# A change to a kernel

A Trainium2 kernel in raw Bass. Each change is traced through the code before it is run; then its result is given, and at the end why.

## The inputs

From the reference program:

~~~python
D_MODEL = 2048
BATCH = 1
SEQ = 256
DEPTH = 2
N_MIXERS = 2
EPS = 1e-6
CHUNK = 128
GMLP_WIDTH = D_MODEL
GMLP_GROUP = 128
GMLP_GROUPS = GMLP_WIDTH // GMLP_GROUP
HEAD_DIM = 128
HEADS_PER_GROUP = D_MODEL // 256
DILATION_CONFIGS = ((128, 1), (512, 4), (2048, 16))
N_DIL = len(DILATION_CONFIGS)
ATTN_WIDTH = HEADS_PER_GROUP * HEAD_DIM
QKV_WIDTH = 3 * N_DIL * ATTN_WIDTH
ROT_DIM = HEAD_DIM // 4
ROPE_THETA = 500000.0
FFN_DIM = 5632
CONV_WIDTH = 3
kernel_name = "hybrid_gmlp_dilated_attn_convffn"
_drawn_inputs = setup_inputs
def setup_inputs(seed: int = 0) -> dict:
    key = jax.random.key(seed)
    ks = jax.random.split(key, 24)
    n_a = (DEPTH + 1) // 2
    n_b = DEPTH // 2
    f32 = jnp.float32
    def dense(k, shape, fan_in):
        return jax.random.normal(k, shape, f32) * (fan_in ** -0.5)
    def gain(k, shape):
        return 1.0 + 0.02 * jax.random.normal(k, shape, f32)
    return {
        "x": jax.random.normal(ks[0], (BATCH, SEQ, D_MODEL), f32),
        "a_ln": gain(ks[1], (n_a, D_MODEL)),
        "a_w_in": dense(ks[2], (n_a, D_MODEL, 2 * GMLP_WIDTH), D_MODEL),
        "a_sgu_ln_g": gain(ks[3], (n_a, GMLP_WIDTH)),
        "a_sgu_ln_b": 0.02 * jax.random.normal(ks[4], (n_a, GMLP_WIDTH), f32),
        "a_w_s": dense(ks[5], (n_a, GMLP_GROUPS, CHUNK, CHUNK), CHUNK),
        "a_b_s": gain(ks[6], (n_a, GMLP_GROUPS, CHUNK)),
        "a_w_out": dense(ks[7], (n_a, GMLP_WIDTH, D_MODEL), GMLP_WIDTH),
        "b_ln": gain(ks[8], (n_b, D_MODEL)),
        "b_w_qkv": dense(ks[9], (n_b, D_MODEL, QKV_WIDTH), D_MODEL),
        "b_w_o": dense(ks[10], (n_b, ATTN_WIDTH, D_MODEL), ATTN_WIDTH),
        "ffn_ln": gain(ks[11], (DEPTH, D_MODEL)),
        "ffn_w_gate": dense(ks[12], (DEPTH, D_MODEL, FFN_DIM), D_MODEL),
        "ffn_w_up": dense(ks[13], (DEPTH, D_MODEL, FFN_DIM), D_MODEL),
        "ffn_conv_w": dense(ks[14], (DEPTH, CONV_WIDTH, FFN_DIM), CONV_WIDTH),
        "ffn_conv_b": 0.02 * jax.random.normal(ks[15], (DEPTH, FFN_DIM), f32),
        "ffn_w_down": dense(ks[16], (DEPTH, FFN_DIM, D_MODEL), FFN_DIM),
        "final_ln": gain(ks[17], (D_MODEL,)),
    }
def setup_inputs(seed=0):
    import zlib
    import numpy as np
    out = dict(_drawn_inputs(seed))
    spreads = {}
    factors = {'a_ln': 3.035,
     'a_sgu_ln_g': 7.091,
     'a_sgu_ln_b': 6.998,
     'a_b_s': 4.583,
     'b_ln': 8.0,
     'ffn_ln': 3.277,
     'ffn_conv_b': 4.669,
     'final_ln': 2.82}
    for name, (base, spread) in spreads.items():
        noise = np.random.default_rng([zlib.crc32(name.encode()), seed]).standard_normal(out[name].shape)
        drawn = base * np.exp(spread * noise) if base else spread * noise
        out[name] = __import__('jax').numpy.asarray(drawn.astype(out[name].dtype))
    for name, factor in factors.items():
        out[name] = (out[name] * factor).astype(out[name].dtype)
    return out
~~~

## The kernel

This version passes the check below. Parts that the changes do not touch are left out, as marked.

~~~python
from contextlib import ExitStack
import numpy as np
import concourse.bass as bass
from concourse import mybir
F32 = mybir.dt.float32
F32R = mybir.dt.float32r
BF16 = mybir.dt.bfloat16
ACT = mybir.ActivationFunctionType
ALU = mybir.AluOpType
AX_X = mybir.AxisListType.X
P = 128
S = 256
D = 2048
KT = D // P
FFN = 5632
FB = FFN // P
HEADS = 8
GROUPS = 3
E = 128
CHUNK = 128
EPS = 1e-6
ROT = E // 4
# ... lines 23 to 26 left out
UT = 8
# ... lines 28 to 31 left out
U_U = U_V + KT * KT // UT
# ... lines 33 to 35 left out
U_QKV = U_D0 + KT * FB // UT
V_TILES = 4
V_BLOCKS = HEADS * GROUPS // V_TILES
V_UNITS = V_TILES * KT // UT
HEAD_UNITS = 2 * GROUPS * KT // UT
U_HEADS = U_QKV + (V_BLOCKS - 1) * V_UNITS
U_VLAST = U_HEADS + HEADS * HEAD_UNITS
U_WO = U_VLAST + V_UNITS
U_F1 = U_WO + KT * HEADS // UT
# ... lines 45 to 51 left out
HEAD_PAIRS = GROUPS
P_WO = P_QKV + HEADS * HEAD_PAIRS
# ... lines 54 to 61 left out
COLS = 4 * P
BLOCKS = D // COLS
# ... lines 64 to 70 left out
SKEW = 32
LINE = 256
# ... lines 73 to 75 left out
FIRST_KT = UT // 2
# ... lines 77 to 96 left out
Q0 = S + (GROUPS - 1) * P
SC = 2 * Q0
# ... lines 99 to 102 left out
def trunk(nc, w_stream, x_t, gain_d, vecs_d, ln_row, ws_t, bs_row, mask_d, rope_d, fin_row, out):
    with ExitStack() as ctx:
        def sb(name, shape, dt=F32):
            return ctx.enter_context(nc.sbuf_tensor(name, shape, dt))
        def sem(name):
            return ctx.enter_context(nc.semaphore(name))
# ... lines 109 to 111 left out
        w_hi = [sb(f"w_hi{i}", [P, UC + LINE // 4], F32R) for i in range(RING)]
        w_lo = [sb(f"w_lo{i}", [P, UC + LINE // 4], F32R) for i in range(RING)]
# ... lines 114 to 116 left out
        arena_bytes = FB * row + LINE
        sb("moving", [P, (KT + FB) * 2 * S + (SKEW + LINE) // 4])
# ... lines 119 to 148 left out
        fin_rinv = sb("fin_rinv", [P, 2])
        def place(name, at, shape, dt=F32):
            assert at + int(np.prod(shape[1:])) * 4 <= arena_bytes
            return nc.alloc_sbuf_tensor_at(name, shape, dt, offset=arena_at + at)
        hid = place("hid", LINE - SKEW, [P, FB, 2 * S], F32R)
        BLK = S * 4
        V = place("V", 0, [P, 2, D])
        U = place("U", KT * BLK, [P, KT, S])
        GX = place("GX", 2 * KT * BLK, [P, KT, 2 * S], F32R)
        at = 4 * KT * BLK
        WS = place("WS", at, [P, KT, P])
        BS = place("BS", at + 8 * BLK, [P, KT, P])
        v_junk = place("v_junk", 2 * KT * BLK, [P, D // 2])
        ln_gain = place("ln_gain", 3 * KT * BLK, [P, D])
        ln_bias = place("ln_bias", 3 * KT * BLK + D * 4, [P, D])
        warm_r = place("warm_r", 2 * KT * BLK, [P, 2 * S], F32R)
        warm_b = place("warm_b", 2 * KT * BLK + 2 * BLK, [P, 2 * S], BF16)
        OX = place("OX", 0, [P, HEADS, 2 * S], F32R)
        at = HEADS * 2 * BLK
        QK = [place(f"QK{i}", at + i * 6 * BLK, [P, GROUPS, 2, S]) for i in range(2)]
        at += 12 * BLK
        VA = place("VA", at, [P, 2, HEADS * GROUPS * E])
        at += 2 * HEADS * GROUPS * E * 4
        swap = place("swap", at, [P, 2, S])
# ... lines 173 to 179 stand in the diff
                    for i in range(2)] + [place("down_tok2", at - 4 * SC * 4, [P, 2, COLS])]
# ... lines 181 to 186 stand in the diff
        acc = [ctx.enter_context(nc.psum_tensor(f"acc{i}", [P, 2, 2 * S], F32)) for i in range(2)]
        sc_ps = ctx.enter_context(nc.psum_tensor("sc_ps", [P, 3, 512], F32))
        sc_flat = sc_ps[:, :, :].rearrange("p b c -> p (b c)")
        misc = ctx.enter_context(nc.psum_tensor("misc", [P, 512], F32))
        v_acc = [acc[0], acc[1], sc_ps, acc[1]]
        mix_ps = [sc_ps[:, 2, 0:S], misc[:, 0:S]]
        out_ps = [sc_ps[:, 2, 0:S], misc[:, 0:S]]
        score_parts = ((0, Q0, 0), (Q0, SC, Q0))
        turned = [sc_ps[:, 0, :], sc_ps[:, 1, :], sc_ps[:, 2, :], misc[:, :]]
        raw_landed = [sem(f"raw_landed{i}") for i in range(RING)]
        raw_half = [sem(f"raw_half{i}") for i in range(HALVED)]
        hi_half = sem("hi_half")
# ... lines 199 to 207 left out
        out_written = sem("out_written")
# ... lines 209 to 243 left out
        gx_hi = sem("gx_hi")
        gx_ready = sem("gx_ready")
        tap2 = sem("tap2")
        tap1 = sem("tap1")
        tap0 = sem("tap0")
        silued = sem("silued")
        hid_made = sem("hid_made")
        hid_hi = sem("hid_hi")
        hid_ready = sem("hid_ready")
        swapped = sem("swapped")
        rope_sin = sem("rope_sin")
# ... lines 255 to 260 stand in the diff
        maxed = sem("maxed")
        exped = sem("exped")
        rsum_inv = sem("rsum_inv")
        normed = sem("normed")
        p_turned = sem("p_turned")
        pt_ready = sem("pt_ready")
        attended = sem("attended")
        o_hi = sem("o_hi")
        o_ready = sem("o_ready")
        down_copied = sem("down_copied")
        down_turned = sem("down_turned")
        h_to_turn = sem("h_to_turn")
# ... lines 273 to 282 left out
        y_out_dve = [sem(f"y_out_dve{t}") for t in range(2)]
        y_out_act = [sem(f"y_out_act{t}") for t in range(2)]
# ... lines 285 to 289 left out
            return ap.rearrange("p (a b) -> p a b", a=4)
        def vec(c):
            return vecs[:, c:c + 1]
        def placed(tiles, slot, u, a=0, b=UC):
            at = SKEW // 4 if u < U_U or U_QKV <= u < U_HEADS or U_VLAST <= u < U_WO else 0
            return tiles[slot][:, at + a:at + b]
        def by_chunk(ap):
            return ap.rearrange("p g (n t) -> p g n t", n=2)
        def mixed_of(g):
            return V[:, :, P * g:P * (g + 1)]
        def mixed_pair(j):
            return V[:, :, 2 * P * j:2 * P * (j + 1)].rearrange("p n (g t) -> p g n t", g=2)
# ... lines 302 to 307 stand in the diff
        @block.sync
        def _(sp):
            def load(u, q, slot):
                sp.dma_start(raw[slot][:, :], w_stream[u, :, :]).then_inc(raw_landed[slot], 16)
            def load_x(i):
                sp.dma_start(h[:, 2 * i:2 * i + 2, :], x_t[:, 2 * i:2 * i + 2, :]).then_inc(x_landed[i], 16)
            for u in range(RING):
                if u in X_UNITS:
                    load_x(X_UNITS.index(u))
                if u < HALVED:
                    sp.dma_start(raw[u][:, 0:UC // 2], w_stream[u, :, 0:UC // 2]).then_inc(raw_half[u], 16)
                    sp.dma_start(raw[u][:, UC // 2:UC], w_stream[u, :, UC // 2:UC]).then_inc(raw_landed[u], 16)
                else:
                    load(u, 0, u)
            for u in range(RING, OPENING):
                if u in X_UNITS:
                    load_x(X_UNITS.index(u))
                sp.wait_ge(lo_ready, u + 1 - RING)
                load(u, u // RING, u % RING)
            sp.dma_start(vecs[:, :], vecs_d).then_inc(vecs_landed, 16)
            with sp.Fori(OPENING // RING, UNITS // RING) as q:
# ... lines 329 to 347 stand in the diff
            nc.gpsimd.memset(eps[:, :], EPS).then_inc(cleared, 1)
            nc.gpsimd.memset(gu[:, :, 0:2], 0.0).then_inc(cleared, 1)
            nc.gpsimd.memset(ident[:, :], 0.0).then_inc(cleared, 1)
            pool.wait_ge(cleared, 4)
            nc.gpsimd.affine_select(out=ident[:, :], in_=ident[:, :], compare_op=ALU.not_equal, fill=1.0,
                                    base=0, pattern=[[-1, P]], channel_multiplier=1).then_inc(ident_set, 1)
            def norm_sums(n, pairs):
                pool.wait_ge(ms_ready, n)
                nc.gpsimd.memset(ssum[:, :], 0.0).then_inc(ss_clear, 1)
                pool.wait_ge(ss_clear, n + 1)
                with pool.Fori(0, pairs) as i:
                    pool.wait_ge(squared, pairs * (n - 1) + 1 + i)
# ... lines 360 to 376 left out
            for j in range(KT // 2 - 1):
                pool.wait_ge(gelued, P_U + j + 1)
                pool.wait_ge(mix_ready, 2 * j + 2)
                nc.gpsimd.tensor_tensor(by_chunk(U[:, 2 * j:2 * j + 2, :]), by_chunk(U[:, 2 * j:2 * j + 2, :]),
                                        mixed_pair(j), ALU.mult).then_inc(gated, 1)
# ... lines 382 to 391 left out
        def _(act):
            def split_step(first, s, rounds=0):
# ... lines 394 to 397 left out
                nc.scalar.activation(placed(w_hi, slot, c), raw[slot][:, :], ACT.Copy).then_inc(hi_ready, 1)
            def settled():
                act.wait_ge(vecs_landed, 16)
            def high_copy(pair, s, done):
                act.wait_ge(units_done, done)
                nc.scalar.activation(hc[:, :, :], acc[s][:, :, 0:S], ACT.Copy).then_inc(hcopied, 1)
            def square_pair(n, pr):
                nc.scalar.activation(sq[:, :, :], h[:, pair_of(pr), :], ACT.Square).then_inc(squared, 1)
            def norm_pair(n, pr):
                wait_pos(act, ss_added, NORM_PAIRS * n + pr)
                settled()
                for b in range(2):
# ... lines 410 to 412 left out
                    nc.scalar.activation(to, source, ACT.Copy,
# ... lines 414 to 419 left out
            def v_evac(c, t):
                act.wait_ge(units_done, U_V + V_DONE[c])
                act.wait_ge(tok_rinv_ready, 1)
                nc.scalar.activation(V[:, t, COLS * c:COLS * (c + 1)], v_acc[c][:, t, :], ACT.Gelu_apprx_tanh,
                                     scale=tok_rinv[:, t:t + 1], accum_out=v_rows[:, t, c:c + 1]).then_inc(v_gelued, 1)
            def v_square(n):
                t, half = n // 2, n % 2
                act.wait_ge(v_shift_ready, 1)
                wait_pos(act, v_squared, n)
                nc.scalar.activation(v_junk[:, :], V[:, t, D // 2 * half:D // 2 * (half + 1)], ACT.Square,
                                     bias=v_shift[:, t:t + 1], accum_out=v_squares[:, t, half:half + 1])\
# ... lines 431 to 442 left out
            def down_copy(c):
# ... lines 444 to 446 left out
                for t in range(2):
                    nc.scalar.activation(down_of(c)[:, t, :], acc[c % 2][:, t, :], ACT.Copy).then_inc(down_copied, 1)
            def h_turn(n):
# ... lines 450 to 452 left out
                nc.scalar.activation(h[:, 2 * n:2 * n + 2, :].rearrange("p a b -> p (a b)"), turned[n % 4], ACT.Copy)\
# ... lines 454 to 460 left out
            def y_out(t):
                act.wait_ge(y_biased, 1)
                act.wait_ge(y_squared, 2 * BLOCKS - 1 + t)
                nc.scalar.activation(fin_std[:, t:t + 1], y_rows[:, t, BLOCKS - 1:BLOCKS], ACT.Sqrt,
                                     bias=y_bias[:, t:t + 1], scale=1.0 / D).then_inc(fin_rms[t], 1)
                act.wait_ge(fin_rinv_ready[t], 1)
                for c in (1, 2):
                    at = Z[:, t, COLS * c:COLS * (c + 1)]
                    nc.scalar.activation(at, at, ACT.Copy, scale=fin_rinv[:, t:t + 1]).then_inc(y_out_act[t], 1)
            def ffn_evac(layer, pair, j, stage, s, done):
# ... lines 471 to 484 left out
                if stage == 3:
                    act.wait_ge(hid_made, f + 1)
                    settled()
                    nc.scalar.activation(hid[:, j, 0:S], hidden[:, :], ACT.Copy).then_inc(hid_hi, 1)
# ... lines 489 to 532 left out
            nc.scalar.activation(std[:, 0:1], eps[:, :], ACT.Copy).then_inc(rms_ready, 1)
            act.wait_ge(gain_landed, 16)
            def x_high(kt):
                act.wait_ge(x_landed[kt // 2], 16)
                nc.scalar.activation(X[:, kt, 0:S], h[:, kt, :], ACT.Copy, scale=gain[:, kt:kt + 1]).then_inc(x_hi, 1)
# ... lines 538 to 541 left out
            for u in range(HALVED):
                act.wait_ge(raw_half[u], 16)
                nc.scalar.activation(placed(w_hi, u, u, 0, UC // 2), raw[u][:, 0:UC // 2], ACT.Copy).then_inc(hi_half, 1)
# ... lines 545 to 547 left out
                nc.scalar.activation(placed(w_hi, u, u, UC // 2, UC), raw[u][:, UC // 2:UC], ACT.Copy).then_inc(hi_ready, 1)
# ... lines 549 to 570 left out
            for k in range(4, KT * KT // UT + 4):
# ... lines 572 to 576 left out
                if k == 8:
                    act.wait_ge(v_var_ready, 1)
                    act.wait_ge(cleared, 4)
                    nc.scalar.activation(v_std[:, :], v_var[:, :], ACT.Sqrt, bias=eps[:, :], scale=1.0 / D)\
                        .then_inc(v_std_ready, 1)
                for jg in range(NORM_PAIRS):
                    if k == gx_step(jg):
                        act.wait_ge(gated, jg + 1)
                        act.wait_ge(v_normed, 2 * BLOCKS)
                        nc.scalar.activation(GX[:, pair_of(jg), 0:S], U[:, pair_of(jg), :], ACT.Copy).then_inc(gx_hi, 1)
# ... lines 587 to 597 left out
            def va_evac(b, done):
                act.wait_ge(units_done, done)
                act.wait_ge(tok_rinv_ready, 2)
                nc.scalar.activation(VA[:, 0, COLS * b:COLS * (b + 1)], acc[b % 2][:, 0, :], ACT.Copy,
                                     scale=tok_rinv[:, 0:1]).then_inc(va_ready[0], 1)
            def evac(h_, m, stage):
                pair, par = P_QKV + HEAD_PAIRS * h_ + m, h_ % 2
                if stage == 0:
                    act.wait_ge(units_done, U_HEADS + HEAD_UNITS * h_ + 4 * (m + 1))
                    act.wait_ge(pair_summed, pair)
                    nc.scalar.activation(hc[:, :, :], acc[(pair - P_QKV + 1) % 2][:, :, 0:S], ACT.Copy).then_inc(hcopied, 1)
                if stage == 1:
                    gi = GROUPS * h_ + m
                    act.wait_ge(pair_taken, pair + 1 - ADDED_QKV)
                    act.wait_ge(swap_clear, 1)
                    wait_pos(act, roped, gi)
                    nc.scalar.activation(swap[0:HALF, :, :], QK[par][2 * HALF:3 * HALF, m, :, :], ACT.Copy)\
# ... lines 615 to 620 stand in the diff
                    nc.scalar.activation(sm[:, a:b], sm[:, a:b], ACT.Exp, bias=nmax[:, t:t + 1],
# ... lines 622 to 629 stand in the diff
                nc.scalar.activation(by_parity(OX[:, h_, 0:S]), parities(out_ps[h_ % 2]), ACT.Copy).then_inc(o_hi, 1)
            def head_step(h_, t):
                last = h_ - 1
                if last >= 0:
                    if t in (0, 1):
                        evac(last, GROUPS - 1, t)
                    if t == 0 and 0 < last < HEADS - 1:
                        head_out(last - 1)
                    if t == 4:
                        softmax_exp(last)
                    if t == (8 if h_ < HEADS else 7):
# ... lines 641 to 646 stand in the diff
                    rms(2)
                    nc.scalar.activation(tok_std[:, :], misc[:, S:S + 2], ACT.Sqrt, bias=eps[:, :]).then_inc(tok_rms, 1)
                if s == V_UNITS + 1 or s > V_UNITS and s % V_UNITS == 0:
                    va_evac(s // V_UNITS - 1, U_QKV + s // V_UNITS * V_UNITS)
            for h_ in range(HEADS):
                for t in range(HEAD_UNITS):
                    split_step(U_HEADS + HEAD_UNITS * h_, t)
                    if h_ == 0 and t == 0:
                        va_evac(V_BLOCKS - 2, U_HEADS)
                    head_step(h_, t)
            for t in range(V_UNITS):
                split_step(U_VLAST, t)
# ... lines 659 to 664 stand in the diff
            head_out(last)
            with act.Fori(0, 4) as i:
                for s in range(2, 6):
                    c = s // 2 - 1
                    split_step(U_WO, s, rounds=i)
                    if s % 2:
                        residual(3, P_WO + 2 * i + c, 2 * i + c)
            for s in range(2, 4):
                split_step(U_F1, s)
            ffn(1, U_F1, P_F1, U_D1, P_D1)
            last_down()
        @block.vector
        def _(dve):
            def split_step(first, s, rounds=0):
# ... lines 679 to 681 left out
                nc.vector.tensor_tensor(placed(w_lo, slot, c), raw[slot][:, :], placed(w_hi, slot, c), ALU.subtract)\
# ... lines 683 to 694 left out
            def x_low(n, pr):
                for b in range(2):
# ... lines 697 to 700 left out
                    nc.vector.scalar_tensor_tensor(to, source, vecs[:, one(GAINS[n] + 2 * pr + b)], high,
                                                   ALU.mult, ALU.subtract).then_inc(x_ready, 1)
            def take_pair(pair):
                dve.wait_ge(pair_summed, pair + 1)
                nc.vector.tensor_tensor(gu[:, :, 2:S + 2], tsum[:, :, :], over(rinv, 2), ALU.mult)\
# ... lines 706 to 717 left out
            def ffn_evac(layer, pair, j, stage, s):
# ... lines 719 to 722 left out
                if stage == 1:
                    dve.wait_ge(tap2, f + 1)
                    nc.vector.scalar_tensor_tensor(conv[:, :], gu[:, 0, 1:S + 1], vecs[:, one(cv + FB + j)], conv[:, :],
                                                   ALU.mult, ALU.add).then_inc(tap1, 1)
                    dve.wait_ge(tap1, f + 1)
                    nc.vector.scalar_tensor_tensor(conv[:, :], gu[:, 0, 0:S], vecs[:, one(cv + j)], conv[:, :],
                                                   ALU.mult, ALU.add).then_inc(tap0, 1)
                if stage == 2:
                    dve.wait_ge(silued, f + 1)
                    dve.wait_ge(hid_ready, f + 1)
                    nc.vector.tensor_tensor(hidden[:, :], act_g[:, :], gu[:, 1, 2:S + 2], ALU.mult)\
                        .then_inc(hid_made, 1)
                if stage == 3:
                    dve.wait_ge(hid_hi, f + 1)
                    nc.vector.tensor_tensor(hid[:, j, S:2 * S], hidden[:, :], hid[:, j, 0:S], ALU.subtract)\
# ... lines 738 to 766 left out
                    dve.wait_ge(units_done, U_D1 + LAST_UNITS * (c + 1))
                else:
                    dve.wait_ge(first_half_done, 1)
                dve.wait_ge(h_turned, NORM_PAIRS)
                nc.vector.tensor_tensor(turned_h(t, c), by_tile(acc[c % 2][:, t, :]), turned_h(t, c), ALU.add)\
                    .then_inc(y_added, 1)
            def y_gain(c, t):
                dve.wait_ge(fin_landed, 16)
                dve.wait_ge(y_added, 2 * c + t + 1)
                nc.vector.tensor_tensor(by_tile(Z[:, t, COLS * c:COLS * (c + 1)]), turned_h(t, c),
                                        by_tile(fin_gain[:, COLS * c:COLS * (c + 1)]), ALU.mult).then_inc(y_gained, 1)
            def y_out(t):
# ... lines 779 to 790 stand in the diff
                        split_step(U_D1, s)
                    if s >= LAST_UNITS:
                        c, k = s // LAST_UNITS - 1, s % LAST_UNITS
                        if k < 2:
                            y_add(c, k)
                        elif k < 4:
                            y_gain(c, k - 2)
                    if s == BLOCKS * LAST_UNITS - 3:
                        dve.wait_ge(y_squared, 2 * (BLOCKS - 1))
                        nc.vector.reduce_sum(y_part[:, :], y_rows[:, :, 0:BLOCKS - 1], AX_X).then_inc(y_parted, 1)
                        dve.wait_ge(y_parted, 1)
                        nc.vector.tensor_scalar(y_bias[:, :], y_part[:, :], 1.0 / D, EPS, ALU.mult, ALU.add)\
# ... lines 803 to 810 left out
            def first_low(kt):
                dve.wait_ge(x_hi, kt + 1)
                nc.vector.scalar_tensor_tensor(X[:, kt, S:2 * S], h[:, kt, :], gain[:, kt:kt + 1], X[:, kt, 0:S],
                                               ALU.mult, ALU.subtract).then_inc(x_ready, 1)
# ... lines 815 to 822 left out
            for u in range(HALVED):
                dve.wait_ge(hi_half, u + 1)
                nc.vector.tensor_tensor(placed(w_lo, u, u, 0, UC // 2), raw[u][:, 0:UC // 2], placed(w_hi, u, u, 0, UC // 2),
                                        ALU.subtract).then_inc(lo_half, 1)
# ... lines 827 to 829 left out
                nc.vector.tensor_tensor(placed(w_lo, u, u, UC // 2, UC), raw[u][:, UC // 2:UC],
                                        placed(w_hi, u, u, UC // 2, UC), ALU.subtract).then_inc(lo_ready, 1)
# ... lines 832 to 838 left out
            for s in range(OPENING - AHEAD, BLOCKS * BLOCK_UNITS + 4):
# ... lines 840 to 846 left out
                if s == BLOCKS * BLOCK_UNITS + 2:
# ... lines 848 to 850 left out
                    nc.vector.tensor_scalar(v_shift[:, :], v_sum[:, :], -1.0 / D, None, ALU.mult).then_inc(v_shift_ready, 1)
            def v_norm(c, t):
                at = V[:, t, COLS * c:COLS * (c + 1)]
                dve.wait_ge(ln_landed, 32)
                nc.vector.scalar_tensor_tensor(at, at, v_shift[:, t:t + 1], ln_gain[:, COLS * c:COLS * (c + 1)],
                                               ALU.add, ALU.mult).then_inc(v_gained, 1)
                dve.wait_ge(v_gained, 2 * c + t + 1)
                nc.vector.scalar_tensor_tensor(at, at, v_rinv[:, t:t + 1], ln_bias[:, COLS * c:COLS * (c + 1)],
                                               ALU.mult, ALU.add).then_inc(v_normed, 1)
# ... lines 860 to 865 left out
            def gx_low(jg):
                dve.wait_ge(gx_hi, jg + 1)
                nc.vector.tensor_tensor(GX[:, pair_of(jg), S:2 * S], U[:, pair_of(jg), :],
                                        GX[:, pair_of(jg), 0:S], ALU.subtract).then_inc(gx_ready, 1)
            for k in range(4, KT * KT // UT + 4):
# ... lines 871 to 873 left out
                if k == 33:
                    dve.wait_ge(gelued, P_U + NORM_PAIRS)
                    dve.wait_ge(mix_ready, KT)
                    nc.vector.tensor_tensor(by_chunk(U[:, KT - 2:, :]), by_chunk(U[:, KT - 2:, :]),
                                            mixed_pair(NORM_PAIRS - 1), ALU.mult).then_inc(gated, 1)
# ... lines 879 to 910 left out
            def va_evac(b, done):
                dve.wait_ge(units_done, done)
                nc.vector.tensor_scalar(VA[:, 1, COLS * b:COLS * (b + 1)], acc[b % 2][:, 1, :], tok_rinv[:, 1:2], None,
                                        ALU.mult).then_inc(va_ready[1], 1)
            def evac(h_, m, stage):
                pair, par = P_QKV + HEAD_PAIRS * h_ + m, h_ % 2
                if stage == 0:
# ... lines 918 to 921 left out
                    nc.vector.tensor_tensor(QK[par][:, m, :, :], tsum[:, :, :], over(rinv, 2), ALU.mult)\
                        .then_inc(pair_taken, 1)
                if stage == 1:
                    gi = GROUPS * h_ + m
                    rows = 3 * HALF
                    dve.wait_ge(rope_landed, 16)
                    dve.wait_ge(swapped, 2 * gi + 2)
                    nc.vector.tensor_tensor(swap[0:rows, :, :], swap[0:rows, :, :],
                                            rope[0:rows, 1, None, :].broadcast_to([rows, 2, S]), ALU.mult)\
                        .then_inc(rope_sin, 1)
                    nc.vector.tensor_tensor(QK[par][0:rows, m, :, :], QK[par][0:rows, m, :, :],
                                            rope[0:rows, 0, None, :].broadcast_to([rows, 2, S]), ALU.mult)\
                        .then_inc(rope_cos, 1)
                    dve.wait_ge(rope_sin, gi + 1)
# ... lines 936 to 941 stand in the diff
                for a, b, c in score_parts:
                    nc.vector.scalar_tensor_tensor(sm[:, a:b], sc_flat[:, c:c + b - a], float(E) ** -0.5, mask[:, a:b],
                                                   ALU.mult, ALU.add).then_inc(masked, 1)
                for t, (a, b, _) in enumerate(score_parts):
                    dve.wait_ge(masked, 2 * h_ + t + 1)
                    nc.vector.reduce_max(nmax[:, t:t + 1], sm[:, a:b], AX_X, negate=True).then_inc(maxed, 1)
            def normalize(h_):
                dve.wait_ge(exped, 2 * h_ + 2)
                nc.vector.reciprocal(rrec[:, :], rsum[:, :]).then_inc(rsum_inv, 1)
                dve.wait_ge(rsum_inv, h_ + 1)
                for t, (a, b, _) in enumerate(score_parts):
                    nc.vector.tensor_scalar(sm[:, a:b], sm[:, a:b], rrec[:, t:t + 1], None, ALU.mult)\
                        .then_inc(normed, 1)
            def head_out(h_):
                dve.wait_ge(o_hi, h_ + 1)
                nc.vector.tensor_tensor(by_parity(OX[:, h_, S:2 * S]), parities(out_ps[h_ % 2]), by_parity(OX[:, h_, 0:S]),
                                        ALU.subtract).then_inc(o_ready, 1)
            def head_step(h_, t):
                last = h_ - 1
                if last >= 0:
                    if t in (0, 1):
                        evac(last, GROUPS - 1, t)
                    if t == 0 and 0 < last < HEADS - 1:
                        head_out(last - 1)
                    if t == 3:
# ... lines 967 to 974 stand in the diff
                    inverse_rms(2)
                    dve.wait_ge(tok_rms, 2)
                    nc.vector.reciprocal(tok_rinv[:, :], tok_std[:, :]).then_inc(tok_rinv_ready, 1)
                    dve.wait_ge(tok_rinv_ready, 2)
                if s == V_UNITS + 1 or s > V_UNITS and s % V_UNITS == 0:
                    va_evac(s // V_UNITS - 1, U_QKV + s // V_UNITS * V_UNITS)
            for h_ in range(HEADS):
                for t in range(HEAD_UNITS):
                    split_step(U_HEADS + HEAD_UNITS * h_, t)
                    if h_ == 0 and t == 0:
                        va_evac(V_BLOCKS - 2, U_HEADS)
                    head_step(h_, t)
            for t in range(V_UNITS):
                split_step(U_VLAST, t)
# ... lines 989 to 994 stand in the diff
            head_out(last)
            for s in range(2, 2 * NORM_PAIRS + 2):
                pr = s // 2 - 1
                if s % 2 == 0:
                    dve.wait_ge(pair_summed, P_WO + pr)
                    residual(3, P_WO + pr, pr, pr % 2, U_WO + 2 * (pr + 1))
                split_step(U_WO, s)
                if s % 2 and pr >= LOW_LATER:
                    x_low(3, pr - LOW_LATER)
            for k in range(LOW_LATER):
                x_low(3, NORM_PAIRS - LOW_LATER + k)
# ... lines 1006 to 1010 left out
        def _(pe):
            def multiply(u, slot, tiles, needs=None):
                pe.wait_ge(lo_ready, u + 1)
                for n, (bank, moving, kt, first, last) in enumerate(tiles):
# ... lines 1015 to 1018 left out
                    nc.tensor.matmul(bank, hi, moving[:, kt, :], start=first, stop=False)
                    op = nc.tensor.matmul(bank[:, S:2 * S], lo, moving[:, kt, 0:S], start=False, stop=last)
                op.then_inc(units_done, 1)
            def tiles_of(pair_set, moving, k_tiles, n):
                at = [n * UT + t for t in range(UT)]
                return [(acc[pair_set][:, a // k_tiles, :], moving, a % k_tiles, a % k_tiles == 0,
                         a % k_tiles == k_tiles - 1) for a in at]
            def token_unit(u, slot, banks, moving, k0, k_tiles, needs=None):
                pe.wait_ge(lo_ready, u + 1)
                for j in range(2):
# ... lines 1029 to 1031 left out
                    hi, lo = placed(w_hi, slot, u, COLS * j, COLS * (j + 1)), placed(w_lo, slot, u, COLS * j, COLS * (j + 1))
                    for t in range(2):
                        bank = banks[:, t, :]
                        xh, xl = moving[:, kt, P * t:P * (t + 1)], moving[:, kt, S + P * t:S + P * (t + 1)]
                        nc.tensor.matmul(bank, xh, hi, start=(kt == 0), stop=False)
                        nc.tensor.matmul(bank, xl, hi, start=False, stop=False)
                        op = nc.tensor.matmul(bank, xh, lo, start=False, stop=(kt == k_tiles - 1))
                op.then_inc(units_done, 1)
            def first_unit(u):
                for j in range(2):
                    hi, lo = placed(w_hi, u, u, COLS * j, COLS * (j + 1)), placed(w_lo, u, u, COLS * j, COLS * (j + 1))
# ... lines 1043 to 1046 left out
                    for bank, xh, xl in halves:
                        nc.tensor.matmul(bank, xh, hi, start=(j == 0), stop=False)
                    pe.wait_ge(x_ready, j + 1)
                    for bank, xh, xl in halves:
                        nc.tensor.matmul(bank, xl, hi, start=False, stop=False)
                    pe.wait_ge((lo_half, lo_ready)[j], u + 1)
                    for bank, xh, xl in halves:
                        op = nc.tensor.matmul(bank, xh, lo, start=False, stop=False)
# ... lines 1055 to 1077 left out
            def pairs_by_depth(u, pair, moving, needs, n=None, ms_at=5):
                for k in range(FIRST):
                    p, at = k % 2, k // 2 * FIRST_KT
                    if k < 2:
                        wait_pos(pe, pair_summed, pair + p - 1)
                    multiply(u + k, k % RING, [(acc[p][:, b, :], moving, kt, kt == 0, kt == KT - 1)
                                               for kt in range(at, at + FIRST_KT) for b in range(2)],
# ... lines 1085 to 1104 left out
            def last_down():
# ... lines 1106 to 1118 left out
                for t in range(2):
                    for n in range(LAST_UNITS - ENDING, LAST_UNITS):
# ... lines 1121 to 1123 left out
                        for j in range(2):
                            kt = 2 * n + j
                            hi, lo = w_hi[slot][:, COLS * j:COLS * (j + 1)], w_lo[slot][:, COLS * j:COLS * (j + 1)]
                            bank = acc[c % 2][:, t, :]
                            xh, xl = hid[:, kt, P * t:P * (t + 1)], hid[:, kt, S + P * t:S + P * (t + 1)]
                            nc.tensor.matmul(bank, xh, hi, start=False, stop=False)
                            nc.tensor.matmul(bank, xl, hi, start=False, stop=False)
                            op = nc.tensor.matmul(bank, xh, lo, start=False, stop=(kt == FB - 1))
# ... lines 1132 to 1161 left out
            for n, (tile, cols) in enumerate(((warm_r, 512),) * 8):
                nc.tensor.matmul(acc[1][:, 1, 0:cols], tile[:, 0:P], tile[:, 0:cols], start=True, stop=True)
# ... lines 1164 to 1183 left out
                    pe.wait_ge(v_normed, 2 * (g // 4 + 1))
                    wait_pos(pe, mix_ready, g - 1)
                    pe.wait_ge(ws_masked, 1)
                    for n in range(2):
                        op = nc.tensor.matmul(mix_ps[g % 2][:, P * n:P * (n + 1)],
                                              V[:, n, P * g:P * (g + 1)], WS[:, g, :], start=True, stop=True)
                    op.then_inc(mixed, 1)
            def gx_needed(kt):
                if kt % 2 == 0:
                    pe.wait_ge(gx_ready, kt // 2 + 1)
            product(U_AO, P_AO, KT // 2, GX, KT, gx_needed, deep=True)
            product(U_F0, P_F0, FB, X, KT, normed_ready(1), 1)
# ... lines 1196 to 1206 stand in the diff
                pe.wait_ge(normed, 2 * h_ + 2)
                for a, b, c in score_parts:
                    for n in range((b - a) // P):
                        op = nc.tensor.transpose(sc_flat[:, c + P * n:c + P * (n + 1)], sm[:, a + P * n:a + P * (n + 1)],
                                                 ident[:, :])
                op.then_inc(p_turned, 1)
            def attend(h_):
                pe.wait_ge(pt_ready, 2 * h_ + 2)
                for t in range(2):
# ... lines 1216 to 1228 stand in the diff
                if h_ >= 0:
                    if t == 2:
                        scores(h_)
                    if t == 6:
                        p_turn(h_)
                    if t == 9 and h_ < HEADS - 2:
                        attend(h_)
            def v_block(b, u0, needs=None):
                for n in range(V_UNITS):
                    u = u0 + n
                    token_unit(u, u % RING, acc[b % 2], X, 2 * n, KT, needs)
                    if b == 0 and n == 0:
# ... lines 1241 to 1244 left out
                    if b == V_BLOCKS - 1:
                        of_last(HEADS - 1, n)
            for b in range(V_BLOCKS - 1):
                if b < 2:
                    pe.wait_ge(down_copied, 2 * (BLOCKS - 1 + b))
                else:
                    for t in range(2):
                        pe.wait_ge(va_ready[t], b - 1)
                v_block(b, U_QKV + V_UNITS * b, normed_ready(2) if b == 0 else None)
            for h_ in range(HEADS):
                for t in range(HEAD_UNITS):
                    m = t // 4
                    pair = HEAD_PAIRS * h_ + m
                    if t % 4 == 0:
                        if pair < 2:
                            for n in range(2):
                                pe.wait_ge(va_ready[n], V_BLOCKS - 2 + pair)
# ... lines 1262 to 1269 left out
            last = HEADS - 1
            def out_tiles(n, kts):
                return [(acc[n // 2][:, n % 2, :], OX, kt, kt == 0, kt == HEADS - 1) for kt in kts]
            def out_part(n, kts):
                for t, (bank, moving, kt, first, last_tile) in zip(kts, out_tiles(n, kts)):
                    hi, lo = w_hi[n][:, t * P:(t + 1) * P], w_lo[n][:, t * P:(t + 1) * P]
                    nc.tensor.matmul(bank, hi, moving[:, kt, :], start=first, stop=False)
                    op = nc.tensor.matmul(bank[:, S:2 * S], lo, moving[:, kt, 0:S], start=False, stop=last_tile)
                return op
            early = range(HEADS - 2)
# ... lines 1280 to 1282 left out
            attend(last - 1)
            pe.wait_ge(lo_ready, U_WO + 2)
            out_part(1, early)
            attend(last)
            pe.wait_ge(lo_ready, U_WO + 3)
            out_part(2, early)
            pe.wait_ge(o_ready, HEADS - 1)
            for n in range(3):
                out_part(n, [HEADS - 2])
            pe.wait_ge(o_ready, HEADS)
            for n in range(3):
                out_part(n, [HEADS - 1]).then_inc(units_done, 1)
            multiply(U_WO + 3, 3, out_tiles(3, range(HEADS)))
            with pe.Fori(1, KT // 4) as i:
                two_pairs(U_WO + 4 * i, P_WO + 2 * i, OX, HEADS)
# ... lines 1298 to 1302 left out
def head_order():
    first, second, rest = list(range(HALF)), list(range(HALF, ROT)), list(range(ROT, E))
# ... lines 1305 to 1310 left out
def stream(a_w_in, a_w_out, b_w_qkv, b_w_o, gate, up, down):
    w_in = blocks(a_w_in)
    ffn = [np.stack([blocks(g), blocks(u)], 1) for g, u in zip(gate, up)]
    qkv = b_w_qkv.reshape(D, 3, GROUPS, HEADS, E).transpose(3, 2, 1, 0, 4)
    qk = qkv[:, :, 0:2][..., np.array(head_order())].reshape(HEADS, 2 * GROUPS, D, E)
    v = by_tokens(qkv[:, :, 2].reshape(HEADS * GROUPS, KT, P, E))
    first = by_tokens(w_in[KT:]).reshape(BLOCKS, BLOCK_UNITS, UT, P, P)
    parts = [np.stack([first[c, n] for c, n in V_ORDER]), w_in[:KT], by_depth(blocks(a_w_out)), ffn[0], by_tokens(blocks(down[0])),
             v[:-1], qk.reshape(-1, P, E), v[-1:], blocks(b_w_o), by_depth(ffn[1].reshape(-1, KT, P, P)), by_tokens(blocks(down[1]))]
# ... lines 1320 to 1341 left out
def kernel(x, a_ln, a_w_in, a_sgu_ln_g, a_sgu_ln_b, a_w_s, a_b_s, a_w_out, b_ln, b_w_qkv, b_w_o,
# ... lines 1343 to 1363 left out
    out = nc.dram_tensor("out", (S, D), F32, kind="ExternalOutput").ap()
    trunk(nc, *args, out)
    r = run_bass_kernel_spmd(nc, [arrays], core_ids=[0])
    return np.asarray(r.results[0]["out"]).reshape(1, S, D)
~~~

## The check

Each version is built for the chip and then run in the instruction-level simulator with its race detector on. The run must end, and the outputs must be finite and agree with the reference within bounds. A version can fail by a data race, a semaphore race, a deadlock, NaN or inf, wrong values, a read of memory that it has not written, or a refusal by the build. The simulator fills memory that was never written with NaN and refuses most reads of bytes that still belong to an earlier tile.

## Change 1, to the kernel above

~~~diff
--- before.py
+++ after.py
@@ -173,7 +173,8 @@
         rope = place("rope", at + 2 * BLK, [P, 2, S])
         at += 4 * BLK
         sm = place("sm", at, [P, SC])
-        pt = [place(f"pt{i}", at + (1 + i) * SC * 4, [P, SC]) for i in range(2)]
+        pt = [place(f"pt{i}", at + (1 + i) * SC * 4, [P, 2, S]) for i in range(2)]
+        p_hi = [place(f"p_hi{i}", at + (1 + i) * SC * 4 + 2 * BLK, [P, 2, S], F32R) for i in range(2)]
         mask = place("mask", at + 3 * SC * 4, [P, SC])
         at += 4 * SC * 4
         down_tok = [nc.alloc_sbuf_tensor_at(f"down_tok{i}", [P, 2, COLS], F32, offset=x_at + (12 + 2 * i) * row)
@@ -181,6 +182,12 @@
         nmax = place("nmax", at, [P, 2])
         rsum = place("rsum", at + 32, [P, 2])
         rrec = place("rrec", at + 64, [P, 2])
+        at += LINE
+        QR = [place(f"QR{i}", at + i * 4 * BLK, [P, 2, 2 * S], F32R) for i in range(2)]
+        at += 8 * BLK
+        p_lo = [place(f"p_lo{i}", at + i * 2 * BLK, [P, 2, S], F32R) for i in range(2)]
+        at += 4 * BLK
+        VS = [place(f"VS{i}", at + i * 2 * BLK, [P, 2, 2, E], F32R) for i in range(2)]
         Z = nc.alloc_sbuf_tensor_at("Z", [P, 2, D], F32, offset=x_at)
         y_junk = nc.alloc_sbuf_tensor_at("y_junk", [P, 2, COLS], F32, offset=x_at + 2 * D * 4)
         fin_gain = nc.alloc_sbuf_tensor_at("fin_gain", [P, D], F32, offset=x_at + 3 * D * 4)
@@ -255,6 +262,11 @@
         rope_cos = sem("rope_cos")
         roped = sem("roped")
         swap_clear = sem("swap_clear")
+        qk_hi = sem("qk_hi")
+        qk_lo = sem("qk_lo")
+        p_low_ready = sem("p_low_ready")
+        v_hi = sem("v_hi")
+        v_lo = sem("v_lo")
         va_ready = [sem(f"va_ready{t}") for t in range(2)]
         scored = sem("scored")
         masked = sem("masked")
@@ -302,6 +314,8 @@
         def pair_tiles(u):
             i = X_UNITS.index(u)
             return 2 * i, 2 * i + 1
+        def first_v(h_):
+            return VA[:, :, E * GROUPS * h_:E * (GROUPS * h_ + 1)]
         def over(ap, n):
             return ap[:, None, :].broadcast_to([P, n, S])
         block = ctx.enter_context(nc.Block())
@@ -329,19 +343,15 @@
                 for slot in range(RING):
                     sp.wait_ge(lo_ready, RING * q + (slot + 1 - RING))
                     load(RING * q + slot, q, slot)
-            def store(t, c):
-                sp.dma_start(out[P * t:P * (t + 1), COLS * c:COLS * (c + 1)], Z[:, t, COLS * c:COLS * (c + 1)])\
-                    .then_inc(out_written, 16)
+            def store(t, half):
+                cols = slice(D // 2 * half, D // 2 * (half + 1))
+                sp.dma_start(out[P * t:P * (t + 1), cols], Z[:, t, cols]).then_inc(out_written, 16)
             for t in range(2):
-                sp.wait_ge(y_out_act[t], 1)
-                store(t, 1)
-                sp.wait_ge(y_out_dve[t], 1)
-                store(t, 3)
-                sp.wait_ge(y_out_act[t], 2)
-                store(t, 2)
-                sp.wait_ge(y_out_dve[t], 2)
-                store(t, 0)
-            sp.wait_ge(out_written, 8 * 16)
+                for half in range(2):
+                    sp.wait_ge(y_out_dve[t], half + 1)
+                    sp.wait_ge(y_out_act[t], half + 1)
+                    store(t, half)
+            sp.wait_ge(out_written, 4 * 16)
         @block.gpsimd
         def _(pool):
             nc.gpsimd.memset(mean_w[:, :], 1.0 / D).then_inc(cleared, 1)
@@ -615,6 +625,9 @@
                         .then_inc(swapped, 1)
                     nc.scalar.activation(swap[2 * HALF:3 * HALF, :, :], QK[par][0:HALF, m, :, :], ACT.Copy)\
                         .then_inc(swapped, 1)
+            def qk_high(h_):
+                act.wait_ge(roped, GROUPS * h_ + 1)
+                nc.scalar.activation(QR[h_ % 2][:, :, 0:S], QK[h_ % 2][:, 0, :, :], ACT.Copy).then_inc(qk_hi, 1)
             def softmax_exp(h_):
                 for t, (a, b, _) in enumerate(score_parts):
                     act.wait_ge(maxed, 2 * h_ + t + 1)
@@ -622,8 +635,12 @@
                                          accum_out=rsum[:, t:t + 1]).then_inc(exped, 1)
             def p_turn(h_):
                 act.wait_ge(p_turned, h_ + 1)
-                for a, b, c in score_parts:
-                    nc.scalar.activation(pt[h_ % 2][:, a:b], sc_flat[:, c:c + b - a], ACT.Copy).then_inc(pt_ready, 1)
+                nc.scalar.activation(p_hi[h_ % 2][:, :, :], sc_ps[:, 0:2, 0:S], ACT.Copy).then_inc(pt_ready, 1)
+                nc.scalar.activation(pt[h_ % 2][:, :, :], sc_ps[:, 0:2, S:2 * S], ACT.Copy).then_inc(pt_ready, 1)
+            def v_high(h_):
+                for n in range(2):
+                    act.wait_ge(va_ready[n], GROUPS * h_ // V_TILES + 1)
+                nc.scalar.activation(VS[h_ % 2][:, 0, :, :], first_v(h_), ACT.Copy).then_inc(v_hi, 1)
             def head_out(h_):
                 act.wait_ge(attended, h_ + 1)
                 settled()
@@ -641,6 +658,10 @@
                         p_turn(last)
                 if h_ < HEADS and t >= 4 and t % 4 < 2:
                     evac(h_, t // 4 - 1, t % 4)
+                if h_ < HEADS and t == 6:
+                    qk_high(h_)
+                if h_ < HEADS - 1 and t == 10:
+                    v_high(h_)
             for s in range(4, (V_BLOCKS - 1) * V_UNITS):
                 split_step(U_QKV, s)
                 if s == V_UNITS:
@@ -659,6 +680,7 @@
                 head_step(HEADS, t)
             last = HEADS - 1
             va_evac(V_BLOCKS - 1, U_WO)
+            v_high(last)
             split_step(U_WO, 0)
             head_out(last - 1)
             split_step(U_WO, 1)
@@ -779,12 +801,12 @@
                 dve.wait_ge(fin_rms[t], 1)
                 nc.vector.reciprocal(fin_rinv[:, t:t + 1], fin_std[:, t:t + 1]).then_inc(fin_rinv_ready[t], 1)
                 dve.wait_ge(fin_rinv_ready[t], 1)
+                nc.vector.tensor_scalar(Z[:, t, 0:COLS], Z[:, t, 0:COLS], fin_rinv[:, t:t + 1], None, ALU.mult)\
+                    .then_inc(y_out_dve[t], 1)
                 c = BLOCKS - 1
                 nc.vector.scalar_tensor_tensor(by_tile(Z[:, t, COLS * c:COLS * (c + 1)]), turned_h(t, c),
                                                fin_rinv[:, t:t + 1], by_tile(fin_gain[:, COLS * c:COLS * (c + 1)]),
                                                ALU.mult, ALU.mult).then_inc(y_out_dve[t], 1)
-                nc.vector.tensor_scalar(Z[:, t, 0:COLS], Z[:, t, 0:COLS], fin_rinv[:, t:t + 1], None, ALU.mult)\
-                    .then_inc(y_out_dve[t], 1)
             def last_down():
                 for s in range(4, BLOCKS * LAST_UNITS):
                     if U_D1 + s + AHEAD < UNITS:
@@ -936,6 +958,18 @@
                     dve.wait_ge(rope_cos, gi + 1)
                     nc.vector.tensor_tensor(QK[par][0:rows, m, :, :], QK[par][0:rows, m, :, :], swap[0:rows, :, :],
                                             ALU.add).then_inc(roped, 1)
+            def qk_low(h_):
+                dve.wait_ge(qk_hi, h_ + 1)
+                nc.vector.tensor_tensor(QR[h_ % 2][:, :, S:2 * S], QK[h_ % 2][:, 0, :, :], QR[h_ % 2][:, :, 0:S],
+                                        ALU.subtract).then_inc(qk_lo, 1)
+            def p_low(h_):
+                dve.wait_ge(pt_ready, 2 * h_ + 2)
+                nc.vector.tensor_tensor(p_lo[h_ % 2][:, :, :], sc_ps[:, 0:2, 0:S], p_hi[h_ % 2][:, :, :],
+                                        ALU.subtract).then_inc(p_low_ready, 1)
+            def v_low(h_):
+                dve.wait_ge(v_hi, h_ + 1)
+                nc.vector.tensor_tensor(VS[h_ % 2][:, 1, :, :], first_v(h_), VS[h_ % 2][:, 0, :, :],
+                                        ALU.subtract).then_inc(v_lo, 1)
             def mask_scores(h_):
                 dve.wait_ge(mask_landed, 16)
                 dve.wait_ge(scored, h_ + 1)
@@ -967,8 +1001,14 @@
                         mask_scores(last)
                     if t == 5:
                         normalize(last)
+                    if t == (8 if h_ < HEADS else 7):
+                        p_low(last)
                 if h_ < HEADS and t >= 4 and t % 4 < 2:
                     evac(h_, t // 4 - 1, t % 4)
+                if h_ < HEADS and t == 7:
+                    qk_low(h_)
+                if h_ < HEADS - 1 and t == 11:
+                    v_low(h_)
             for s in range(4, (V_BLOCKS - 1) * V_UNITS):
                 split_step(U_QKV, s)
                 if s == V_UNITS:
@@ -989,6 +1029,7 @@
                 head_step(HEADS, t)
             last = HEADS - 1
             va_evac(V_BLOCKS - 1, U_WO)
+            v_low(last)
             split_step(U_WO, 0)
             head_out(last - 1)
             split_step(U_WO, 1)
@@ -1196,11 +1237,19 @@
             first_down()
             def scores(h_):
                 pe.wait_ge(roped, GROUPS * (h_ + 1))
-                for g in range(GROUPS):
+                pe.wait_ge(qk_lo, h_ + 1)
+                kh, kl = QR[h_ % 2][:, 1, 0:S], QR[h_ % 2][:, 1, S:2 * S]
+                for t in range(2):
+                    qh, ql = QR[h_ % 2][:, 0, P * t:P * (t + 1)], QR[h_ % 2][:, 0, S + P * t:S + P * (t + 1)]
+                    bank = sc_flat[:, Q0 * t:Q0 * t + S]
+                    nc.tensor.matmul(bank, qh, kh, start=True, stop=False)
+                    nc.tensor.matmul(bank, qh, kl, start=False, stop=False)
+                    nc.tensor.matmul(bank, ql, kh, start=False, stop=True)
+                for g in range(1, GROUPS):
                     for t in range(2):
                         q = QK[h_ % 2][:, g, 0, P * t:P * (t + 1)]
-                        a, b = (0, S) if g == 0 else (P * t, P * (t + 1))
-                        c = Q0 * t + (S + P * (g - 1) if g else 0)
+                        a, b = P * t, P * (t + 1)
+                        c = Q0 * t + S + P * (g - 1)
                         op = nc.tensor.matmul(sc_flat[:, c:c + b - a], q, QK[h_ % 2][:, g, 1, a:b], start=True, stop=True)
                 op.then_inc(scored, 1)
             def p_turn(h_):
@@ -1216,13 +1265,18 @@
                     pe.wait_ge(va_ready[t], (GROUPS * h_ + GROUPS - 1) // V_TILES + 1)
                 def v(g, t):
                     return VA[:, t, E * (GROUPS * h_ + g):E * (GROUPS * h_ + g + 1)]
-                both = pt[h_ % 2][:, :].rearrange("p (t c) -> p t c", t=2)
+                pe.wait_ge(p_low_ready, h_ + 1)
+                pe.wait_ge(v_lo, h_ + 1)
                 for n in range(2):
-                    nc.tensor.matmul(out_ps[h_ % 2], v(0, n), both[:, :, P * n:P * (n + 1)], start=(n == 0), stop=False)
+                    vh, vl = VS[h_ % 2][:, 0, n, :], VS[h_ % 2][:, 1, n, :]
+                    ph, pl = p_hi[h_ % 2][:, :, P * n:P * (n + 1)], p_lo[h_ % 2][:, :, P * n:P * (n + 1)]
+                    nc.tensor.matmul(out_ps[h_ % 2], vh, ph, start=(n == 0), stop=False)
+                    nc.tensor.matmul(out_ps[h_ % 2], vh, pl, start=False, stop=False)
+                    nc.tensor.matmul(out_ps[h_ % 2], vl, ph, start=False, stop=False)
                 for t in range(2):
                     for g in range(1, GROUPS):
                         op = nc.tensor.matmul(out_ps[h_ % 2][:, P * t:P * (t + 1)], v(g, t),
-                                              both[:, t, S + P * (g - 1):S + P * g], start=False,
+                                              pt[h_ % 2][:, t, P * (g - 1):P * g], start=False,
                                               stop=(t == 1 and g == GROUPS - 1))
                 op.then_inc(attended, 1)
             def of_last(h_, t):
~~~

### Trace

1. The hunks, in order.
- `pt` shrinks to [P, 2, S], and `p_hi` (F32R) takes the upper half of each old slot.
- `QR`, `p_lo` and `VS` (F32R pairs) are placed after `rrec`.
- Five semaphores are added: `qk_hi`, `qk_lo`, `p_low_ready`, `v_hi`, `v_lo`.
- `first_v` is a view of `VA`.
- The stores become four half-row DMAs, ending on 4*16.
- ACT gains `qk_high` (t 6) and `v_high` (t 10, last after `va_evac`). Its `p_turn` writes `p_hi` and `pt`.
- DVE `y_out` swaps the order of columns 0 and 3.
- DVE gains `qk_low` (t 7), `p_low` (t 8 or 7) and `v_low` (t 11, plus last).
- PE `scores` does group 0 by three F32R products. `attend` does the same with V and P.

2. Does the arena hold it? With BLK = 1024, OX ends at 16384, QK at 28672, VA at 53248, swap and rope at 57344. sm ends at 61440, the two pt slots at 69632, mask at 73728. After the 256-byte line, `at` is 73984. QR takes 2*4096, reaching 82176. p_lo takes 2*2048, reaching 86272. VS takes 2*2048, reaching 90368. `arena_bytes = FB * row + LINE` gives 44*2048 + 256 = 90368 if row is 2048. The line defining row is left out. `moving` has 60*512 + 72 words = 123168 bytes, which is 16 rows + 90368 + 32 at row 2048. The assert uses `<=`, so the exact fit is accepted.

3. Do the slots overlap inside? pt0 is 61440..63488, p_hi0 63488..65536, pt1 65536..67584, p_hi1 67584..69632, and mask starts at 69632. QR is 2*512*4 = 4096 bytes and VS is 2*2*128*4 = 2048. All are disjoint.

4. Who else uses bytes 73984..90368? `hid` blocks 36..43 and the early BS do. The first new write is `qk_high(0)`, behind `roped` 1, which stands behind `units_done` U_HEADS+4. PE completes matmuls in program order, so layer 0's reads of hid are over. Layer 1's hid writes need F1 units, which PE issues after `attend(last)`, whose own waits cover the helpers. Neither end of the lifetime is exposed.

5. Is QK group 0 complete when `qk_high(h)` reads it? For h = 0, `evac(0,0,1)` at t 5 produces `roped` 1, and ACT waits `GROUPS * h_ + 1` = 1 at t 6. Rope touches only 48 rows. The other rows come from the stage 0 write that increments `pair_taken`, and ACT waited for that in evac stage 1. For h = 7 the value is 22, also made at t 5. DVE `qk_low` waits `qk_hi` h+1, which follows both writes. DVE rewrites QK[par] group 0 two heads later, after its own wait on `qk_hi`, so ACT's read is ordered before it.

6. Can QR be overwritten while PE reads it? `qk_high(2)` writes QR[0], and `scores(0)` reads it at PE step (1,2). ACT waited at (2,4) for units_done U_HEADS+28, later on PE than that. `qk_low(0)` finished before `scores(0)` through `qk_lo` 1. DVE's low half at (2,7) follows `qk_hi` 3. The same spacing holds at head 7.

7. Scores in PSUM: `bank = sc_flat[:, Q0 * t:Q0 * t + S]` is columns 0..255 of bank t. Three products run start, accumulate, stop. Could the later start=True products at columns 256 and 384 of that bank spoil group 0? The Trainium skill's PSUM page says that start clears bits and not data; group 0 of both banks is already finished, so its sums stand. The product is [128,128] by [128,256], with both operands F32R. Omitting low times low leaves a second-order error.

8. Transposes: part t is written to bank t, keys n at 128n, groups 1 and 2 at 256 and 384. `p_hi` takes `sc_ps[:, 0:2, 0:S]` and `pt` takes `S:2 * S`. `attend` reads `pt[..][:, t, P * (g - 1):P * g]`, 0..127 for g 1 and 128..255 for g 2, which matches. `p_hi[:, :, P*n:..]` is [128,2,128], 256 moving columns for the 256 of out_ps.

9. Do ACT and DVE meet on banks 0 and 1? `p_low` waits `pt_ready` 2h+2, meaning both ACT copies have finished. It has one PSUM input and one SBUF input, output to SBUF, which is legal on VectorE. No conflict there.

10. Can PE overwrite banks 0 and 1 before `p_low` reads them? For h 0..5, `attend(h)` waits `p_low_ready` h+1 and precedes `scores(h+1)`. Head 6 differs: `attend(6)` is issued in the tail, after `scores(7)` at unit 2 of the last V block. `scores(7)` itself waits for `roped` 24 and `qk_lo` 8. `qk_low(7)` is at DVE (7,7), before `p_low(6)` at (7,8), so `qk_lo` does not cover it. `roped` 24 comes from `evac(7,2,1)` at (8,1), issued after `p_low(6)`. Is issue enough? The skill calls VectorE's queue strict FIFO, says that the next op does not start until the pipe empties, and that increments fire on completion. The read is over when `roped` reaches 24.

11. p_hi and p_lo reuse: `p_turn(2)` at ACT (3,8) writes p_hi[0], last read by `attend(0)` at PE (1,9). ACT's wait for p_turned 3 is later on PE. `p_low(2)` follows `pt_ready` 6. Head 7 uses slot 1, last read by `attend(5)` at (6,9). Head 6 stays in slot 0, untouched until `attend(6)`.

12. VS: `v_high(h)` waits `va_ready` 3h//4+1: 1 for h 0, 5 for h 6, 6 for h 7. Five blocks are ready by (0,0), the sixth after `va_evac(5)`. VS[h%2] was read by `attend(h-2)` at (h-1,9), before the units ACT awaited at (h,8). `v_low` waits `v_hi`, and `attend` waits `v_lo` h+1, produced at (h,11), or in the tail for 7. `first_v` is [P,2,128], equal to VS's half.

13. Deadlock? At (h+1,8) DVE waits for ACT's `p_turn(h)`, which needs PE unit 6 and `normed` from DVE t 5; all lie earlier. `qk_low` at 7 needs ACT t 6, and ACT t 6 needs DVE t 5. `v_low` at 11 needs ACT t 10. In the tail, `p_low(7)` at 7 needs ACT's t 7 and PE's t 6. `v_low(7)` needs `v_high(7)`, placed right after `va_evac` on ACT. Each wait points backward. The bodies of split_step are left out, but no new helper consumes a weight slot.

14. Attend's accumulation: only n = 0's first product starts, covering all 256 columns. Two more accumulate, three more for n = 1, then four fp32 products add by column half. The result is vh·ph + vh·pl + vl·ph plus the other groups.

15. Stores: DVE now finishes column 0, then 3; ACT finishes 1, then 2. Half 0 waits for value 1 of each (columns 0 and 1), half 1 for value 2 (3 and 2). Column 0's op still follows `fin_rinv_ready[t]`. The column 3 op touches other Z bytes. Four DMAs give 64, and the last wait is 64.

16. Weighing: no fault was found. The riskiest access is `p_low(6)`'s PSUM read against `scores(7)`, closed by `pe.wait_ge(roped, GROUPS * (h_ + 1))` with DVE's in-order completion. Residual doubt lies in the exact arena fit with row unprinted, and in the total semaphore count. The forecast is that the version should pass.

Verdict before the run: it passes the check (chance of passing: 87 in 100).

### Result

The version passed the check. It also gave the right result on a Trainium2 chip.

## Why change 1 passed

A near version failed with a data race:

~~~text
PsumBankConflict: PSUM bank conflict (core 0): DVE READ(sc_ps) and the earlier Activation READ(sc_ps) both use PSUM bank 4, partitions 0-31, and nothing orders them: the earlier instruction is Activation instruction #749 and engine DVE is only synchronized with Activation instructions through #748.
Prior Instruction I-1555 : ACT Activation out=[dt.float32@pt0_68_set:[[512, 128], [1, 512]]] in=[dt.float32@sc_ps_set+256:[[1536, 128], [512, 2], [1, 256]], 0, 1, 0] func=ActivationFunctionType.Copy  update:S[pt_ready]++1
[cut]
~~~

From that version to this one:

~~~diff
--- before.py
+++ after.py
@@ -964,5 +964,5 @@
                                         ALU.subtract).then_inc(qk_lo, 1)
             def p_low(h_):
-                dve.wait_ge(pt_ready, 2 * h_ + 1)
+                dve.wait_ge(pt_ready, 2 * h_ + 2)
                 nc.vector.tensor_tensor(p_lo[h_ % 2][:, :, :], sc_ps[:, 0:2, 0:S], p_hi[h_ % 2][:, :, :],
                                         ALU.subtract).then_inc(p_low_ready, 1)
~~~

The easiest break is `p_low`. DVE subtracts straight out of `sc_ps[:, 0:2, 0:S]`, while ACT's `p_turn` makes two copies from the same two banks: columns 0..255 into `p_hi`, then 256..511 into `pt`. Each increments `pt_ready` by one. `dve.wait_ge(pt_ready, 2 * h_ + 2)` holds DVE back until both copies of head h have completed.

The value `2 * h_ + 1` would cover everything `p_low` consumes, since `p_hi` is finished after the first copy. It does not cover the bank. The near version's message names this pair: a DVE read of `sc_ps` against the ACT Copy with input `sc_ps_set+256`, output `pt0_68_set`, with DVE synchronized only through #748 and the copy being #749. The two reads touch disjoint columns of bank 4. The message reports that as a conflict, and the Trainium skill's PSUM page agrees: two engines on one bank and quadrant collide, reads against reads included.

PE's next use of the banks is also held off. `attend` waits on `p_low_ready`; for head 6, whose `attend` comes after `scores(7)`, `roped` 24 is incremented by a DVE instruction issued after `p_low(6)`. Before the change DVE did not read these banks after the transposes, so this ordering was not needed.

The trace in hindsight. Step 9 decided it: "`p_low` waits `pt_ready` 2h+2, meaning both ACT copies have finished", exactly the line the near version weakens. One false reason stands in step 10: "the next op does not start until the pipe empties". The Vector page qualifies this: a next op that is not held starts earlier. The step's other reason, the in-order queue, carries it. Recounting gives 90368 bytes for the arena, 24 for `roped` and 64 for the stores, as written. Step 2 guessed row at 2048 because its line is left out, and steps 10 and 13 rest partly on left-out bodies. The pass settles the arena doubt for the build; the semaphore total fits too.

To carry over. When a second engine starts reading a PSUM bank that another engine is evacuating in several instructions, check that its wait counts every one of those instructions, not only the one whose output it uses; disjoint columns of one bank still collide.
